# Paired-block mixer stage: recurrence chain cut into per-step pieces, with ScalarE and VectorE put in written order

A Trainium2 kernel in Tile, reviewed for correctness before it was run.

## The reference

~~~python
import math
import jax, jax.numpy as jnp
from jax import lax
import numpy as np
D_MODEL = 1024
BATCH = 1
SEQ = 2048
DEPTH = 1
HEAD_DIM = 64
CONV_WIDTH = D_MODEL // 2
CONV_GROUPS = CONV_WIDTH // HEAD_DIM
CONV_K = 3
LRU_WIDTH = D_MODEL
LRU_HEADS = LRU_WIDTH // HEAD_DIM
LRU_CONV_K = 4
LRU_C = 8.0
MIX_WIDTH = CONV_WIDTH + LRU_WIDTH
IN_COLS = 3 * CONV_WIDTH + 2 * LRU_WIDTH
D_FF = 4 * D_MODEL
EPS = 1e-6
kernel_name = "hymba_style_shortconv_rglru_block"
def rmsnorm(x, g):
    xf = x.astype(jnp.float32)
    y = xf * lax.rsqrt(jnp.mean(xf * xf, axis=-1, keepdims=True) + EPS)
    return (y * g.astype(jnp.float32)).astype(x.dtype)
def causal_dwconv(x, w):
    k_len = w.shape[0]
    s = x.shape[1]
    xp = jnp.pad(x, ((0, 0), (k_len - 1, 0), (0, 0)))
    y = w[0] * xp[:, 0:s]
    for k in range(1, k_len):
        y = y + w[k] * xp[:, k:k + s]
    return y
def block_diag_linear(x, w, b):
    bt, s, _ = x.shape
    xh = x.reshape(bt, s, LRU_HEADS, HEAD_DIM)
    y = jnp.einsum('bshi,hij->bshj', xh, w).reshape(bt, s, LRU_WIDTH)
    return y + b
def rg_lru(x, w_a, b_a, w_x, b_x, lam):
    r = jax.nn.sigmoid(block_diag_linear(x, w_a, b_a).astype(jnp.float32))
    i = jax.nn.sigmoid(block_diag_linear(x, w_x, b_x).astype(jnp.float32))
    log_a = -LRU_C * r * jax.nn.softplus(-lam.astype(jnp.float32))
    a = jnp.exp(log_a)
    mult = jnp.sqrt(-jnp.expm1(2.0 * log_a))
    bx = mult * (i * x.astype(jnp.float32))
    def combine(lhs, rhs):
        a1, b1 = lhs
        a2, b2 = rhs
        return a1 * a2, a2 * b1 + b2
    _, h = lax.associative_scan(combine, (a, bx), axis=1)
    return h.astype(x.dtype)
def setup_inputs(seed: int = 0) -> dict:
    key = jax.random.key(seed)
    ks = jax.random.split(key, 20)
    L = DEPTH
    nrm = jax.random.normal
    x = nrm(ks[0], (BATCH, SEQ, D_MODEL), jnp.float32)
    norm_mix_g = 1.0 + 0.02 * nrm(ks[1], (L, D_MODEL), jnp.float32)
    w_in = nrm(ks[2], (L, D_MODEL, IN_COLS), jnp.float32) * D_MODEL ** -0.5
    conv_w = nrm(ks[3], (L, CONV_K, CONV_WIDTH), jnp.float32) * CONV_K ** -0.5
    rnn_conv_w = nrm(ks[4], (L, LRU_CONV_K, LRU_WIDTH), jnp.float32) * LRU_CONV_K ** -0.5
    rnn_conv_b = 0.01 * nrm(ks[5], (L, LRU_WIDTH), jnp.float32)
    w_a = nrm(ks[6], (L, LRU_HEADS, HEAD_DIM, HEAD_DIM), jnp.float32) * HEAD_DIM ** -0.5
    b_a = 0.01 * nrm(ks[7], (L, LRU_WIDTH), jnp.float32)
    w_x = nrm(ks[8], (L, LRU_HEADS, HEAD_DIM, HEAD_DIM), jnp.float32) * HEAD_DIM ** -0.5
    b_x = 0.01 * nrm(ks[9], (L, LRU_WIDTH), jnp.float32)
    a_c = jax.random.uniform(ks[10], (L, LRU_WIDTH), jnp.float32, 0.9, 0.999)
    s = a_c ** (1.0 / LRU_C)
    lru_lambda = jnp.log(s) - jnp.log1p(-s)
    g_norm_conv = 1.0 + 0.02 * nrm(ks[11], (L, CONV_WIDTH), jnp.float32)
    g_norm_rnn = 1.0 + 0.02 * nrm(ks[12], (L, LRU_WIDTH), jnp.float32)
    w_out = nrm(ks[13], (L, MIX_WIDTH, D_MODEL), jnp.float32) * MIX_WIDTH ** -0.5
    norm_mlp_g = 1.0 + 0.02 * nrm(ks[14], (L, D_MODEL), jnp.float32)
    w_mlp_in = nrm(ks[15], (L, D_MODEL, D_FF), jnp.float32) * D_MODEL ** -0.5
    w_mlp_out = nrm(ks[16], (L, D_FF, D_MODEL), jnp.float32) * D_FF ** -0.5
    final_norm_g = 1.0 + 0.02 * nrm(ks[17], (D_MODEL,), jnp.float32)
    return {"x": x, "norm_mix_g": norm_mix_g, "w_in": w_in, "conv_w": conv_w,
            "rnn_conv_w": rnn_conv_w, "rnn_conv_b": rnn_conv_b,
            "w_a": w_a, "b_a": b_a, "w_x": w_x, "b_x": b_x,
            "lru_lambda": lru_lambda, "g_norm_conv": g_norm_conv,
            "g_norm_rnn": g_norm_rnn, "w_out": w_out, "norm_mlp_g": norm_mlp_g,
            "w_mlp_in": w_mlp_in, "w_mlp_out": w_mlp_out,
            "final_norm_g": final_norm_g}
def reference(x, norm_mix_g, w_in, conv_w, rnn_conv_w, rnn_conv_b, w_a, b_a,
              w_x, b_x, lru_lambda, g_norm_conv, g_norm_rnn, w_out,
              norm_mlp_g, w_mlp_in, w_mlp_out, final_norm_g):
    split_pts = [CONV_WIDTH, 2 * CONV_WIDTH, 3 * CONV_WIDTH,
                 3 * CONV_WIDTH + LRU_WIDTH]
    for l in range(DEPTH):
        h = rmsnorm(x, norm_mix_g[l])
        u = jnp.einsum('bsd,dc->bsc', h, w_in[l])
        gate_b, gate_c, v, x_r, g = jnp.split(u, split_pts, axis=-1)
        y_conv = gate_b * causal_dwconv(gate_c * v, conv_w[l])
        xr = causal_dwconv(x_r, rnn_conv_w[l]) + rnn_conv_b[l]
        y_rnn = rg_lru(xr, w_a[l], b_a[l], w_x[l], b_x[l], lru_lambda[l])
        y_rnn = y_rnn * jax.nn.gelu(g)
        y = jnp.concatenate([rmsnorm(y_conv, g_norm_conv[l]),
                             rmsnorm(y_rnn, g_norm_rnn[l])], axis=-1)
        x = x + jnp.einsum('bsc,cd->bsd', y, w_out[l])
        h = rmsnorm(x, norm_mlp_g[l])
        z = jnp.square(jax.nn.relu(jnp.einsum('bsd,df->bsf', h, w_mlp_in[l])))
        x = x + jnp.einsum('bsf,fd->bsd', z, w_mlp_out[l])
    return rmsnorm(x, final_norm_g)
_drawn_inputs = setup_inputs
def setup_inputs(seed=0):
    import zlib
    import numpy as np
    out = dict(_drawn_inputs(seed))
    spreads = {}
    factors = {'b_a': 28.086,
     'b_x': 21.869,
     'g_norm_conv': 82.129,
     'g_norm_rnn': 62.939,
     'norm_mlp_g': 13.776,
     'final_norm_g': 23.358}
    for name, (base, spread) in spreads.items():
        noise = np.random.default_rng([zlib.crc32(name.encode()), seed]).standard_normal(out[name].shape)
        drawn = base * np.exp(spread * noise) if base else spread * noise
        out[name] = __import__('jax').numpy.asarray(drawn.astype(out[name].dtype))
    for name, factor in factors.items():
        out[name] = (out[name] * factor).astype(out[name].dtype)
    return out
~~~

## The kernel before

This version passed the check below.

Parts that the change does not touch are left out, as marked.

~~~python
from contextlib import ExitStack
import concourse.bass as bass
import concourse.tile as tile
from concourse import mybir
from concourse._compat import with_exitstack
from concourse.masks import make_identity
F32 = mybir.dt.float32
F32R = mybir.dt.float32r
AF = mybir.ActivationFunctionType
ALU = mybir.AluOpType
MUL, ADD, SUB, MAX = ALU.mult, ALU.add, ALU.subtract, ALU.max
P = 128
SEQ = 2048
D = 1024
KD = D // P
TB = 512
NB = SEQ // TB
NT = TB // P
NLRU = 8
NCONV = 4
COL_B, COL_C, COL_V, COL_X, COL_G = 0, 512, 1024, 1536, 2560
DFF = 4096
NS = DFF // 512
EPS = 1e-6
TSLOTS = 27
WSLOTS = 15
WARM = 6
AHEAD = 2
OUT_AHEAD = 2
# ... lines 30 to 32 left out
IN_AHEAD = 3
SOONER = 200
PERIOD = 4
BG_FROM = 14
BG_UNITS = 24
BG_STEPS = 2
ORDER = (1, 2, 6, 5, 7, 3, 4)
def KEEP(u, n):
    return 3 <= u < n + 3
ROWS = [
# ... lines 43 to 68 left out
):
    nc = tc.nc
    V = nc.vector
# ... lines 72 to 77 left out
    cp = ctx.enter_context(tc.tile_pool(name="cp", bufs=1))
    hp = ctx.enter_context(tc.tile_pool(name="hp", bufs=2))
    tp = ctx.enter_context(tc.tile_pool(name="tp", bufs=TSLOTS))
    wp = ctx.enter_context(tc.tile_pool(name="wp", bufs=WSLOTS))
    xp = ctx.enter_context(tc.tile_pool(name="xp", bufs=3))
    sp = ctx.enter_context(tc.tile_pool(name="sp", bufs=4))
    dp = ctx.enter_context(
        tc.tile_pool(name="dp", bufs=2, space=bass.MemoryType.DRAM)
    )
    psp = ctx.enter_context(
        tc.tile_pool(name="psp", bufs=4, space=bass.MemoryType.PSUM)
    )
    elsewhere = set()
    def temp(name, shape=(P, 2, TB), dt=F32):
        if name in elsewhere:
            return wp.tile(list(shape), dt, tag="w", name=name)
        return tp.tile(list(shape), dt, tag="t", name=name)
    def wtile(name, shape, dt=F32):
        return wp.tile(list(shape), dt, tag="w", name=name)
    def psum(name, shape=(P, 2, TB)):
        return psp.tile(list(shape), F32, tag="ps", name=name)
    def wide(name, extra):
        return xp.tile([P, 2, TB + extra], F32, tag="x", name=name)
    def small(name):
        return sp.tile([P, NT], F32, tag=name, name=name)
# ... lines 103 to 114 left out
    PAIRED = 2
    UNITS = ("x0", "g0", "x1", "c0", "g1", "x2", "v0", "g2", "x3", "b0", "g3", "c1", "v1", "b1")
    COLS = dict(x=COL_X, g=COL_G, c=COL_C, v=COL_V, b=COL_B)
# ... lines 118 to 126 left out
    NU = len(UNITS) + 6
    cache = {}
    def put_by(u, tiles):
        cache[units[u][0]] = []
        for part in tiles:
            row = []
            for t in part:
                d = dp.tile(list(t.shape), F32, name="d_w")
# ... lines 135 to 140 left out
    def load_tiles(srcs, shape, name, new):
# ... lines 142 to 146 left out
        return tiles
    def split_into(hi, lo, src, lo_engine=None):
        nc.scalar.copy(hi, src)
        return (lo_engine or V).tensor_tensor(lo, src, hi.bitcast(F32), SUB).ins
# ... lines 151 to 179 left out
    def take(nm, ahead=AHEAD, lo_engine=None):
# ... lines 181 to 191 left out
        return splits.pop(u)
    def passes(s, m):
        return [(s[0], m[0]), (s[0], m[1]), (s[1], m[0])]
    def mm_cols(ps, w, h, j, lo=0, hi=TB, ks=range(KD)):
        for k in ks:
            pl = passes(w, h)
# ... lines 198 to 206 left out
    def col_unit(nm, h, ahead=AHEAD):
# ... lines 208 to 217 left out
        return ps
    def mm_rows(ps, y, w, j, t, first, final):
        pl = passes(y, w)
        for i, (ys, ws) in enumerate(pl):
# ... lines 222 to 229 left out
    ident = cp.tile([P, P], F32, name="ident")
# ... lines 231 to 233 left out
    ones_r = cp.tile([P, P], F32R, name="ones_r")
# ... lines 235 to 260 left out
    def x_half(b, t, dh):
        return xt[b, t // 2, dh][:, t % 2, :]
    def gain(src):
        g = temp("gain", (P, D))
        nc.sync.dma_start(g, src[None, :].broadcast_to([P, D]))
# ... lines 266 to 277 left out
    def keep_gates():
        for t in gates[:2]:
            d = dp.tile([P, NLRU, P], F32, name="d_gate")
# ... lines 281 to 292 left out
    prm = cp.tile([P, nrows], F32, name="prm")
# ... lines 294 to 309 left out
    warm = cp.tile([P, 1], F32, name="warm")
# ... lines 311 to 332 left out
    HALF = [slice(0, 512), slice(512, D)]
    def norm_tile(b, t, g):
# ... lines 335 to 345 left out
        return xs, root
    def squares(b, ts):
        s2 = [small("s2_%d" % i)[:, : len(ts)] for i in range(2)]
        for i in range(2):
# ... lines 350 to 379 left out
    def new_h():
        return (
            hp.tile([P, KD, TB], F32R, tag="h", name="h_hi"),
            hp.tile([P, KD, TB], F32R, tag="h", name="h_lo"),
        )
    def to_h(xs, h, t, parts=1):
        ps = psum("tps", (P, KD, P))
        for k in range(KD):
# ... lines 388 to 465 left out
    split_unit(3)
    def par(nm, i):
        return prm[:, off[nm] + i : off[nm] + i + 1]
    lam = prm[:, off["lru_lambda"] : off["lru_lambda"] + 8]
    L8 = [P, NLRU]
    sp4 = cp.tile(L8, F32, name="sp4")
    sp8 = cp.tile(L8, F32, name="sp8")
    l_neg = cp.tile(L8, F32, name="l_neg")
    l_u = cp.tile(L8, F32, name="l_u")
    def softplus_begin():
        l_abs = cp.tile(L8, F32, name="l_abs")
# ... lines 477 to 479 left out
    def softplus_end():
        l_d, l_w, l_w2, l_s = (cp.tile(L8, F32, name="l_" + n) for n in ("d", "w", "w2", "s"))
# ... lines 482 to 494 left out
    halo = cp.tile([P, NLRU, 3], F32, name="halo")
    haloc = cp.tile([P, NCONV, 2], F32, name="haloc")
    state = cp.tile([P, NLRU, 1], F32, name="state")
    nc.gpsimd.memset(halo, 0.0)
    nc.gpsimd.memset(haloc, 0.0)
    nc.gpsimd.memset(state, 0.0)
    def split_y(y, nm, c0):
        hi = temp("y_hi", dt=F32R)
        lo = temp("y_lo", dt=F32R)
# ... lines 504 to 509 left out
        return (hi, lo)
    def add_sq(acc, y, q):
        made_at["sq"] = nc.scalar.activation(q, y, AF.Square).ins
        if acc is None:
            return q
        V.tensor_add(acc, acc, q)
        return acc
    def fold(acc):
        V.tensor_add(acc[:, 0, :], acc[:, 0, :], acc[:, 1, :])
    def stats(acc, n, nm, ps=None):
        if ps is None:
            ps = psum("sps", (P, NT))
# ... lines 522 to 534 left out
    def lru_take(pr, psx, row=None):
# ... lines 536 to 543 left out
        return xr_in
    def lru_conv(pr, xr_in):
        c0 = 2 * pr
        xr = temp("xr")
# ... lines 548 to 566 left out
        return xr
    def lru_split(xr):
        xr_hl = (temp("xr_hi", dt=F32R), temp("xr_lo", dt=F32R))
        made_at["xr_lo"] = split_into(*xr_hl, xr)
        return xr_hl
    def lru_gelu(pr, h, row=None):
# ... lines 573 to 579 left out
        return s
    def lru_gates(pr, xr, xr_hl, gs):
        c0 = 2 * pr
        r = temp("r")
# ... lines 584 to 609 left out
        return r, gi, v, gs
    def lru_scan(pr, st, acc):
        c0 = 2 * pr
        r, gi, v, s = st
# ... lines 614 to 624 left out
        return (v, acc) if s is None else lru_out(v, s, acc)
    def lru_out(v, s, acc):
        V.tensor_mul(s, v, s)
        return s, add_sq(acc, s, v)
    def conv_c(pr, h, row2=None):
# ... lines 630 to 635 left out
        return gc
    def conv_v(pr, h, gc, row=None):
        c0 = 2 * pr
        psv = col_unit("v%d" % pr, h)
# ... lines 640 to 646 left out
        return u, cv[:, :, 0:TB]
    def conv_taps(c0, cv):
        u = temp("u")
        for j in range(2):
# ... lines 651 to 661 left out
        return u
    def conv_b(pr, h, acc, uq):
        u, q = uq
        psb = col_unit("b%d" % pr, h)
        V.tensor_mul(u, psb, u)
        return u, add_sq(acc, u, q)
    def spill(nm, t):
        d = dp.tile(list(t.shape), F32, name="d_" + nm)
        made_at["sp"] = nc.sync.dma_start(d, t).ins
        return d
    def refill(nm, d):
        t = temp(nm, tuple(d.shape))
        made_at["sp"] = nc.sync.dma_start(t, d).ins
        return t
    def split_new(src, new, nm, lo_engine=None):
        shape = list(src.shape)
        hi = new(nm + "_hi", shape, F32R)
# ... lines 679 to 681 left out
    class Up:
        def __init__(self, s, by_act=False):
            self.s = s
            self.by_act = by_act
# ... lines 686 to 714 left out
        def multiply(self, i, H):
# ... lines 716 to 729 left out
            for j in range(2):
                for k in range(4):
                    for n, (ws, hs) in enumerate(pl):
# ... lines 733 to 739 left out
                        )
        def drain(self, i, Z):
            def snap(ps):
                t = temp("snap")
                nc.scalar.copy(t, ps)
                return t
            def square(t):
                if self.s < 3 or self.by_act:
                    nc.scalar.activation(t, t, AF.Relu)
# ... lines 749 to 787 left out
    class Down:
        def __init__(self, s):
            self.s = s
            self.ready = {}
# ... lines 792 to 845 left out
        def multiply_last(self, after):
# ... lines 847 to 850 left out
            for t in (0, 2, 1, 3):
# ... lines 852 to 862 left out
                after(t, self.x[t // 2][:, t % 2, :])
        def drain(self, i, b):
            def add(b, dh, ps):
                for th in range(2):
                    V.tensor_add(xt[b, th, dh], ps[th], xt[b, th, dh])
# ... lines 868 to 881 left out
    class Finish:
        def __init__(self, b, dh):
            self.b, self.dh = b, dh
            self.ss = [small("fs_%d" % i) for i in range(2)]
            self.rs = small("fs_r")
        def square(self, t, dh, junk):
            nc.scalar.activation(
                junk, x_half(self.b, t, dh), AF.Square, accum_out=self.ss[dh][:, t : t + 1]
            )
        def first(self):
            self.g = gain(final_norm_g)
            self.junk = temp("sq")
# ... lines 894 to 897 left out
            V.tensor_scalar(self.ss[self.dh], self.ss[self.dh], 1.0 / D, EPS, MUL, ADD)
        def add(self, t, ps):
            dh = 1 - self.dh
            if ps is not None:
# ... lines 902 to 926 left out
        def rows(self, t0, n):
            dh = 1 - self.dh
            for t in range(t0, t0 + n):
# ... lines 930 to 936 left out
                nc.sync.dma_start(outf[r0 : r0 + P, HALF[dh]], xv)
        def tiles(self, other):
            held = []
            def end(t):
# ... lines 941 to 954 left out
    bcs = [cp.tile([P, TB], F32, name="bcs%d" % i) for i in range(2)]
    factors = {}
    nxt = {}
    def next_part(b, n, ps=None):
# ... lines 959 to 961 left out
        if n < 4:
# ... lines 963 to 971 left out
            for k in range(2):
                c = 2 * th + k
                nc.scalar.activation(
                    r[:, k], r[:, k], AF.Square, accum_out=nxt["s2"][dh][:, c : c + 1]
                )
        elif n == 4:
# ... lines 978 to 980 left out
        elif n == 8:
            nc.scalar.copy(bcs[b == NB - 1], spread(nxt["diag"], NT, ps))
    def next_scale(b, q):
        scale_rows(xtt[b, q], 2 * q, bcs[b == NB - 1], 2)
    def next_h():
        nxt["h"] = new_h()
    def next_split(b, q, lo_engine=None):
        ks = slice(2 * q, 2 * q + 2)
        split_into(nxt["h"][0][:, ks], nxt["h"][1][:, ks], xtt[b, q], lo_engine)
    def mixers(b, h, early=None):
        def part(n):
            next_part(b + 1, n)
            if b + 1 == PAIRED:
                next_part(b + 2, n)
        accA = accB = None
        ysB, ysA = [None] * 4, [None] * 2
        row = row2 = None
        if b == 0:
            row, row2 = (row0[:, j : j + 1, :].broadcast_to([P, 2, TB]) for j in range(2))
        xr = lru_conv(0, lru_take(0, col_unit("x0", h), row))
        if early:
            early()
        xs = lru_split(xr)
        if b == 0:
            with tc.issue_after(made_at["xr_lo"]):
                split_gates(gate_raw)
                softplus_begin()
                softplus_end()
        gs = lru_gelu(0, h, row)
        x_in = lru_take(1, col_unit("x1", h), row)
        gc = conv_c(0, h, row2)
        part(0)
        part(1)
        st = lru_gates(0, xr, xs, gs)
        xr = lru_conv(1, x_in)
        ysB[0], accB = lru_scan(0, st, accB)
        xs = lru_split(xr)
        gs = lru_gelu(1, h, row)
        x_in = lru_take(2, col_unit("x2", h), row)
        part(2)
        part(3)
        u = conv_v(0, h, gc, row)
        st = lru_gates(1, xr, xs, gs)
        xr = lru_conv(2, x_in)
        ysB[1], accB = lru_scan(1, st, accB)
        xs = lru_split(xr)
        gs = lru_gelu(2, h, row)
        x_in = lru_take(3, col_unit("x3", h), row)
        part(4)
        ysA[0], accA = conv_b(0, h, accA, u)
        st = lru_gates(2, xr, xs, gs)
        xr = lru_conv(3, x_in)
        ysB[2], accB = lru_scan(2, st, accB)
        xs = lru_split(xr)
        gs = lru_gelu(3, h, row)
        gc = conv_c(1, h, row2)
        st = lru_gates(3, xr, xs, gs)
        ysB[3], accB = lru_scan(3, st, accB)
        fold(accB)
        part(6)
        load_x(b)
        yB = split_y(ysB[0], "g_norm_rnn", 0)
        u = conv_v(1, h, gc, row)
        y1 = split_y(ysB[1], "g_norm_rnn", 2)
        ysA[1], accA = conv_b(1, h, accA, u)
        return ysA, [yB, y1] + ysB[2:], accA, accB
    def conv_stats(acc):
        fold(acc)
        return stats(acc, 512, "A")
    HALVES = {
        "x0": ("x0", "x1"), "x1": ("x2", "x3"), "g0": ("g0", "g1"), "g1": ("g2", "g3"),
        "c": ("c0", "c1"), "v": ("v0", "v1"), "b": ("b0", "b1"),
    }
    PORDER = ("x0", "g0", "x1", "g1", "c", "v", "b")
    sums_of = {}
    in_mlp = []
    def prepare_sums():
        tt = V.tensor_tensor
        W = [P, 4, 256]
        def load(nm, f, k):
            t = xp.tile(W, F32, tag="x", name="w_in") if in_mlp else temp("w_in", W)
            unit = HALVES[nm][f]
            nc.sync.dma_start(t, src_col(w_in, COLS[unit[0]] + 256 * int(unit[1]))[0][k])
            return t
        def split(src):
            hi = temp("sum_hi", W, F32R)
            split_into(hi, src.bitcast(F32R), src)
            return hi
        def put(nm, i, hi, src):
            row = []
            for t in (hi.bitcast(F32), src):
                d = dp.tile(W, F32, name="d_sum")
                nc.sync.dma_start(d, t)
                row.append(d)
            sums_of[nm, i] = row
        for nm in PORDER:
            a11, a21 = load(nm, 0, 0), load(nm, 1, 0)
            yield
            a22 = load(nm, 1, 1)
            yield
            s3 = temp("s3", W)
            tt(s3, a11, a21, SUB)
            tt(a21, a21, a22, ADD)
            yield
            tt(a11, a21, a11, SUB)
            hi = split(s3)
            yield
            put(nm, 7, hi, s3)
            a12 = load(nm, 0, 1)
            hi = split(a21)
            yield
            put(nm, 5, hi, a21)
            tt(a12, a12, a11, SUB)
            yield
            hi = split(a11)
            yield
            put(nm, 6, hi, a11)
            hi = split(a12)
            yield
            put(nm, 3, hi, a12)
            yield
    def step():
        with tc.issue_after(made_at["sp"]):
            next(background, None)
    class In(Up):
        def load(self, i):
            if (self.s, i) in sums_of:
                ds = sums_of[self.s, i]
            else:
                f, k = {1: (0, 0), 2: (0, 1), 4: (1, 1)}[i]
                ds = [part[k] for part in cache[HALVES[self.s][f]]]
            row = []
            for d, nm in zip(ds, ("w_hi", "w_lo")):
                t = wtile(nm, (P, 4, 256), F32R)
                nc.sync.dma_start(t.bitcast(F32), d)
                row.append(t)
            self.ready[i] = tuple(row)
    def mixers2(b, H, rest):
        elsewhere.update(("xr", "xr_hi", "xr_lo", "r", "gi", "gc", "bq"))
        ins = {nm: In(nm) for nm in PORDER}
        seq = [(nm, i) for nm in PORDER[:2] for i in ORDER[:2]]
        seq += [(nm, i) for nm in PORDER[:2] for i in ORDER[2:]]
        seq += [(nm, i) for nm in PORDER[2:] for i in ORDER]
        last = PORDER[-1]
        x_in, begun, v_of, s_of, gc, us = {}, {}, {}, {}, {}, {}
        accA, accB = [], []
        yA = [[None] * 2 for _ in range(2)]
        yB = [[None] * 4 for _ in range(2)]
        def begin(pr, n):
            xr = lru_conv(pr, x_in.pop((pr, n)))
            with tc.issue_after(made_at["gx"]):
                begun[pr, n] = xr, lru_split(xr)
        def chain(pr, n):
            xr, xs = begun.pop((pr, n))
            st = lru_gates(pr, xr, xs, None)
            v_of[pr, n], _ = lru_scan(pr, st, None)
        def add_rows(acc, n, y, q):
            made_at["sq"] = nc.scalar.activation(q, y, AF.Square).ins
            if not acc:
                acc.append(temp("acc"))
                acc.append([False] * 2)
            a = acc[0][:, n, :]
            if acc[1][n]:
                V.tensor_add(a, a, q[:, 0, :])
                V.tensor_add(a, a, q[:, 1, :])
            else:
                V.tensor_add(a, q[:, 0, :], q[:, 1, :])
                acc[1][n] = True
        def spill_y(y):
            d = dp.tile(list(y.shape), F32, name="d_y")
            with tc.issue_after(made_at["sq"]):
                nc.scalar.dma_start(d, y)
            return d
        def out(pr, n):
            v, s = v_of.pop((pr, n)), s_of.pop((pr, n))
            V.tensor_mul(s, v, s)
            add_rows(accB, n, s, v)
            yB[n][pr] = spill_y(s)
        def with_halo(t, hal, c0, n):
            m = hal.shape[2]
            nc.scalar.copy(t[:, :, 0:m], hal[:, c0 : c0 + 2, :])
            nc.gpsimd.tensor_copy(hal[:, c0 : c0 + 2, :], t[:, :, TB : TB + m])
        def new(kind, pr, n):
            if kind == "x":
                t = x_in[pr, n] = wide("xr_in", 3)
                return t[:, :, 3:]
            if kind == "g":
                t = s_of[pr, n] = temp("s")
            elif kind == "c":
                t = gc[pr, n] = temp("gc" if n else "gc0")
            elif kind == "v":
                t = x_in[pr, n] = wide("cv", 2)
                return t[:, :, 2:]
            else:
                t = x_in[pr, n] = temp("bq")
            return t
        def complete(kind, k, f, n, t, ps):
            pr = 2 * k + f
            if kind == "x":
                if t is None:
                    t = new(kind, pr, n)
                    nc.scalar.copy(t, ps)
                with_tail = [(pr, n)] if f == 0 or n == 0 else []
                if f == 1 and n == 0:
                    with_tail.append((pr, 1))
                for key in with_tail:
                    with_halo(x_in[key], halo, 2 * pr, n)
            elif kind == "g":
                if t is None:
                    t = new(kind, pr, n)
                    nc.scalar.activation(t, ps, AF.Gelu_apprx_tanh)
                else:
                    nc.scalar.activation(t, t, AF.Gelu_apprx_tanh)
            elif kind == "c":
                if t is None:
                    nc.scalar.copy(new(kind, pr, n), ps)
            elif kind == "v":
                g = gc.pop((pr, n))
                if t is None:
                    t = new(kind, pr, n)
                    V.tensor_mul(t, ps, g)
                else:
                    V.tensor_mul(t, t, g)
                keys = [(pr, n)] if f == 0 or n == 0 else []
                if f == 1 and n == 0:
                    keys.append((pr, 1))
                for key in keys:
                    cv = x_in.pop(key)
                    with_halo(cv, haloc, 2 * pr, n)
                    us[key] = conv_taps(2 * pr, cv)
            else:
                u = us.pop((pr, n))
                if t is None:
                    t = new(kind, pr, n)
                    V.tensor_mul(u, ps, u)
                else:
                    V.tensor_mul(u, t, u)
                add_rows(accA, n, u, t)
                yA[n][pr] = spill_y(u)
        def drain(p, kind, k, i):
            part = {1: (0, 0), 2: (0, 0), 6: (0, 1), 3: (0, 1), 5: (1, 1), 7: (1, 1)}
            if i == 4:
                complete(kind, k, 1, 0, None, p.x)
                return
            f, n = part[i]
            if i in (1, 6, 5):
                p.t[f, n] = new(kind, 2 * k + f, n)
                nc.scalar.copy(p.t[f, n], p.w if i == 5 else p.x)
            else:
                t = p.t[f, n]
                V.tensor_add(t, {2: p.y if i == 2 else None, 7: p.x, 3: p.w if i == 3 else None}[i], t)
                complete(kind, k, f, n, t, None)
        todo = {}
        def at(n, fn, *args):
            todo.setdefault(min(n, len(seq) - 1), []).append((fn, *args))
        for m in range(8):
            key, first = (m // 2, m % 2), PERIOD * (m + 1)
            at(first + PERIOD, chain, *key)
            at(first, begin, *key)
            at(first + PERIOD + 2, out, *key)
        for n in range(-IN_AHEAD, len(seq)):
            m = n + IN_AHEAD
            if m < len(seq):
                ins[seq[m][0]].load(seq[m][1])
            if n < 0:
                continue
            nm, i = seq[n]
            k = int(nm[1]) if nm[0] in "xg" else 0
            p = ins[nm]
            p.multiply(i, H)
            with tc.high_priority(SOONER):
                drain(p, nm[0], k, i)
            for fn, *args in todo.get(n, ()):
                fn(*args)
            rest(n)
            if nm == last and i == 7:
                ready = [split_y(refill("y", yB[0][pr]), "g_norm_rnn", 2 * pr) for pr in range(2)]
            if nm == last and i == 3:
                load_unit(cursor[0])
                load_x(b, (0,))
            if nm == last and i == 4:
                load_x(b, (1,))
        halves = [[acc[0][:, n : n + 1, :] for n in range(2)] for acc in (accA, accB)]
        return yA, [ready + yB[0][2:], yB[1]], *halves
    def w_out_rows(b, ysB, accB, during, late=None):
        po = [psum("po") for _ in range(NT)]
        held = []
        for pr in range(4):
            w = take("oB%d" % pr, ahead=1 if pr == 1 else OUT_AHEAD)
            y = ysB[pr]
            if pr < 2:
                y2 = ysB[pr + 2]
                if b >= PAIRED:
                    y2 = refill("y", y2)
                ysB[pr + 2] = split_y(y2, "g_norm_rnn", 2 * pr + 4)
            if pr > 1:
                during(pr)
            for t in range(NT):
                if pr < 2 and t == 3:
                    held.append((y, w))
                    continue
                for j in range(2):
                    mm_rows(po[t], y, w, j, t, pr == 0 and j == 0, pr == 3 and j == 1)
            if pr == 1 and late:
                late(po[3].rearrange("p h (k q) -> p (h k) q", q=P))
            if pr == 0 and b + 1 == PAIRED:
                next_part(b + 2, 8, po[3][:, 1, :])
            if pr == 1:
                if b + 1 <= PAIRED:
                    next_part(b + 1, 8, po[3][:, 0, :])
                rB = stats(accB, D, "B", po[3][:, 1, 0:NT])
                for n, (y, w) in enumerate(held):
                    during(n)
                    for j in range(2):
                        mm_rows(po[3], y, w, j, 3, n == 0 and j == 0, False)
        for t in range(NT):
            for dh in range(2):
                xv = x_half(b, t, dh)
                V.scalar_tensor_tensor(xv, po[t][:, dh], rB[:, t : t + 1], xv, MUL, ADD)
    def turn(xs, t, r, ps=None):
        if ps is None:
            ps = psum("tps", (P, KD, P))
        for k in range(KD):
            nc.tensor.transpose(ps[:, k, :], xs[:, k // 4, k % 4 * P : (k % 4 + 1) * P], ident)
        for q in range(4):
            nc.scalar.copy(r[q][:, :, t * P : (t + 1) * P], ps[:, 2 * q : 2 * q + 2, :])
    def w_out_conv(b, ysA, rA, ahead, after, held=1, between=None):
        gmlp = gain(norm_mlp_g[0])
        ws = [take("oA0", ahead=ahead), take("oA1", ahead=0)]
        ys = [
            y if isinstance(y, tuple) else split_y(y, "g_norm_conv", 2 * pr)
            for pr, y in enumerate(ysA)
        ]
        xs = []
        for t in range(NT):
            po = psum("po")
            for pr in range(2):
                for j in range(2):
                    mm_rows(po, ys[pr], ws[pr], j, t, pr == 0 and j == 0, pr == 1 and j == 1)
            if between and t == 1:
                between()
            for dh in range(2):
                xv = x_half(b, t, dh)
                V.scalar_tensor_tensor(xv, po[:, dh], rA[:, t : t + 1], xv, MUL, ADD)
            n_xs, root = norm_tile(b, t, gmlp)
            xs.append(n_xs)
            if t % 2:
                for dh in range(2):
                    keep_x[b, t // 2, dh] = spill("x2", xt[b, t // 2, dh])
            if t and t - 1 < NT - held:
                with tc.issue_after(root):
                    after(t - 1, xs[t - 1])
        return xs
    background = prepare_sums()
    keep_x = {}
    H = {}
# ... lines 1337 to 1346 left out
    def first_operands():
        r = []
        for i in (1, 2):
            w = hp.tile([P, 2, 4, TB], F32R, tag="h", name="H%d" % i)
            operand(i, [[w[:, n, 2 * q : 2 * q + 2] for q in range(2)] for n in range(2)])
            r.append(w)
        return r
    def split_first(ws, n, src):
        i, q = n // 2, n % 2
        ks = slice(2 * q, 2 * q + 2)
        split_into(ws[i][:, 0, ks], ws[i][:, 1, ks], src)
    def other_sums(r0, r1, t2, q):
        V.tensor_tensor(r0[q], r1[q], r0[q], SUB)
        V.tensor_tensor(t2[q], r1[2 + q], r0[q], SUB)
    def later_operands(n, r0, r1, t2):
        if n == 4:
            for q in range(2):
                V.tensor_tensor(r1[q], r1[2 + q], r1[q], SUB)
            split_pair(7, r1[:2])
        if n == 5:
            split_pair(3, r1[2:])
        if n == 6:
            for q in range(2):
                V.tensor_tensor(r0[2 + q], r0[2 + q], t2[q], SUB)
            split_pair(4, r0[2:])
    for b in range(0, NB, 2):
        if b < PAIRED:
            ysA, ysB, accA, accB = mixers(b, h)
            load_xt(b + 1)
            def during(pr):
                next_scale(b + 1, pr)
                if pr == 0:
                    next_h()
                next_split(b + 1, pr)
            w_out_rows(b, ysB, accB, during)
            raw0 = [temp("raw0") for _ in range(4)]
            xs = w_out_conv(b, ysA, conv_stats(accA), 2, lambda t, xs: turn(xs, t, raw0))
            h = nxt["h"]
            h0 = []
            keep_gates()
            def early():
                turn(xs[-1], NT - 1, raw0)
                h0.extend(spill("h0", r) for r in raw0)
            ysA, ysB, accA, accB = mixers(b + 1, h, early)
        else:
            xr0, xr1, xt2 = hs["r"]
            def rest(n):
                if n == 0:
                    half_gates(0)
                    split_pair(5, xr0[:2])
                if n == 22:
                    half_gates(1)
                later_operands(n + 3, xr0, xr1, xt2)
            with tc.manual_schedule(engines={nc.tensor.engine}):
                yA2, yB2, rA2, acc2 = mixers2(b, H, rest)
            elsewhere.clear()
            ysA = []
            def during(pr):
                if pr > 1:
                    ysA.append(split_y(refill("y", yA2[0][pr - 2]), "g_norm_conv", 2 * pr - 4))
            w_out_rows(b, yB2[0], acc2[0], during)
            ysB = [refill("y", d) for d in yB2[1][:2]]
            load_x(b + 1)
            raw0 = [temp("raw0") for _ in range(4)]
            ysB = [split_y(y, "g_norm_rnn", 2 * pr) for pr, y in enumerate(ysB)] + yB2[1][2:]
            xs = w_out_conv(b, ysA, stats(rA2[0], 512, "A"), 2, lambda t, xs: turn(xs, t, raw0))
            ysA = [refill("y", d) for d in yA2[1]]
            accA, accB = rA2[1], acc2[1]
        ups = [Up(s, b < PAIRED) for s in range(NS)]
        r0 = []
        r1 = []
        def during(pr):
            if pr == 0:
                r0.extend((refill("h0", d) for d in h0) if b < PAIRED else raw0)
                r1.extend(first_operands())
            split_first(r1, pr, r0[pr])
            if pr == 3:
                ups[0].load((0,))
        late = None
        if b >= PAIRED:
            late = lambda ps, xs=xs: turn(xs[-1], NT - 1, raw0, ps)
        w_out_rows(b + 1, ysB, accB, during, late)
        rA = conv_stats(accA) if b < PAIRED else stats(accA, 512, "A")
        r1 = [temp("r1") for _ in range(4)]
        t2 = [temp("T2") for _ in range(2)]
        h56 = []
        def rest(t, xs):
            turn(xs, t, r1)
            if t == 0:
                h56.extend((new_operand(6), new_operand(5)))
            sl = slice(t * P, (t + 1) * P)
            for q in range(2):
                t1 = r0[q][:, :, sl]
# ... lines 1440 to 1443 left out
        with tc.manual_schedule(engines={nc.tensor.engine}):
            xs = w_out_conv(b + 1, ysA, rA, 1, rest, 2)
            Z = {}
            in_mlp.append(b)
            seq = [(s, i) for s in range(3) for i in ORDER[:2]]
            seq += [(s, i) for s in range(3) for i in ORDER[2:]]
            seq += [(s, i) for s in range(3, NS) for i in ORDER]
            downs = [Down(s) for s in range(NS // 2)]
            for n in range(-LEAD1, len(seq)):
                m = n + LEAD1
                if m < len(seq):
                    ups[seq[m][0]].prepare(seq[m][1])
                m = n + SUMS1
                if 0 <= m < len(seq):
                    ups[seq[m][0]].sums(seq[m][1])
                if n == -LEAD1:
                    ups[1].load((0,))
                    ups[0].load((1,))
                if n < 0:
                    continue
                s, i = seq[n]
                ups[s].multiply(i, H)
                if s == NS - 1 and i in (3, 4):
                    downs[0].prepare(1, i - 3)
                ups[s].drain(i, Z)
                if n == 0:
                    ups[2].load((0,))
                if n < 2:
                    rest(NT - 2 + n, xs[NT - 2 + n])
                if n == 4:
                    ups[1].load((1,))
                later_operands(n, r0, r1, t2)
                if b < PAIRED and BG_FROM <= n < len(seq) - 9 and i != 3:
                    step()
                if i == 3 and s == 0:
# ... lines 1479 to 1481 left out
                if s == NS - 1:
                    if i in (1, 2):
# ... lines 1484 to 1486 left out
                        downs[0].load(i - 1, hp.tile([P, 4, 2, 512], F32, tag="h", name="w2_first"))
# ... lines 1488 to 1498 left out
            more = b + 2 < NB
            seq = [(s, i, a) for s in range(NS // 2) for i in ORDER for a in range(2)]
            fetched = 5
            for n in range(-LEAD2, len(seq)):
                m = n + LEAD2
                if m < len(seq):
                    s, i, a = seq[m]
                    if m > 1:
                        downs[s].prepare(i, a)
                    if i == 1 and s:
                        downs[s].sums(a)
                    if i == 2:
                        downs[s].last_sum(a)
                for at, bb, dh in ((1, b, 1), (3, b + 1, 1), (9, b + 1, 0)):
                    if n == at:
                        for th in range(2):
                            xt[bb, th, dh] = refill("x2", keep_x[bb, th, dh])
                if n < 0:
                    continue
                while fetched < min(n + LEAD2 + 3, len(seq)):
                    s, i, a = seq[fetched]
                    downs[s].fetch(i, a, Z)
                    fetched += 1
                s, i, a = seq[n]
                end = s == NS // 2 - 1
                if not (end and i == 4):
                    downs[s].multiply(i, a)
                    if a == 1:
                        downs[s].drain(i, b)
                elif a == 1:
                    downs[s].multiply_last(ends[1].tiles(ends[0]))
# ... lines 1530 to 1546 left out
                if end and (i, a) == (5, 0):
                    ends = [Finish(b, 0), Finish(b + 1, 1)]
                    ends[0].first()
                if end and (i, a) == (3, 1):
                    for t in range(NT):
                        ends[0].add(t, None)
                if end and (i, a) == (7, 1):
                    ends[1].first()
        if more:
            xr0, xr1 = ([xtt[b + 2 + n, q] for q in range(4)] for n in range(2))
# ... lines 1557 to 1561 left out
_INS = ["x", "w_in", "w_out", "norm_mlp_g", "w_mlp_in", "w_mlp_out", "final_norm_g",
        "x_t", "rows_t", "gate_w"]
_OUTS = [((1, 2048, 1024), "float32")]
def kernel(**inputs):
# ... lines 1566 to 1588 left out
    for name in _INS:
# ... lines 1590 to 1592 left out
        args.append(nc.dram_tensor(f"in_{name}_dram", a.shape, _mybir.dt.from_np(a.dtype), kind="ExternalInput").ap())
    for i, (shape, dtype) in enumerate(_OUTS):
        dt = _mybir.dt.from_np(_np.dtype(dtype))
        args.append(nc.dram_tensor(f"out_{i}_dram", shape, dt, kind="ExternalOutput").ap())
# ... lines 1597 to 1601 left out
~~~

## The change

The change cuts each LRU chain of the paired mixer into small pieces (convolution, split, gates, tanh, decay, scan, output, sum of squares) and assigns each piece to a step of the 49-step matrix-product sequence. ScalarE and VectorE join TensorE under `tc.manual_schedule`, so the written interleaving replaces the scheduler's priorities. Gelu calls are grouped by step, halo copies into the padded tiles move to GpSimd, and one gate tile moves to the `xp` pool. The aim is to evacuate PSUM on time while the recurrence work fills the gaps evenly.

~~~diff
--- before.py
+++ after.py
@@ -1120,23 +1120,20 @@
         ins = {nm: In(nm) for nm in PORDER}
         seq = [(nm, i) for nm in PORDER[:2] for i in ORDER[:2]]
         seq += [(nm, i) for nm in PORDER[:2] for i in ORDER[2:]]
         seq += [(nm, i) for nm in PORDER[2:] for i in ORDER]
-        last = PORDER[-1]
-        x_in, begun, v_of, s_of, gc, us = {}, {}, {}, {}, {}, {}
+        step_of = {key: n for n, key in enumerate(seq)}
+        x_in, v_of, s_of, gc, us = {}, {}, {}, {}, {}
         accA, accB = [], []
         yA = [[None] * 2 for _ in range(2)]
         yB = [[None] * 4 for _ in range(2)]
-        def begin(pr, n):
-            xr = lru_conv(pr, x_in.pop((pr, n)))
-            with tc.issue_after(made_at["gx"]):
-                begun[pr, n] = xr, lru_split(xr)
-        def chain(pr, n):
-            xr, xs = begun.pop((pr, n))
-            st = lru_gates(pr, xr, xs, None)
-            v_of[pr, n], _ = lru_scan(pr, st, None)
-        def add_rows(acc, n, y, q):
-            made_at["sq"] = nc.scalar.activation(q, y, AF.Square).ins
+        stt, ts, tt = V.scalar_tensor_tensor, V.tensor_scalar, V.tensor_tensor
+        todo = {}
+        def at(n, fn, *args):
+            todo.setdefault(min(n, len(seq) - 1), []).append((fn, *args))
+        def square(y, q):
+            return nc.scalar.activation(q, y, AF.Square).ins
+        def add_rows(acc, n, q):
             if not acc:
                 acc.append(temp("acc"))
                 acc.append([False] * 2)
             a = acc[0][:, n, :]
@@ -1147,51 +1144,140 @@
                 V.tensor_add(a, q[:, 0, :], q[:, 1, :])
                 acc[1][n] = True
         def spill_y(y):
             d = dp.tile(list(y.shape), F32, name="d_y")
-            with tc.issue_after(made_at["sq"]):
-                nc.scalar.dma_start(d, y)
+            nc.scalar.dma_start(d, y)
             return d
-        def out(pr, n):
-            v, s = v_of.pop((pr, n)), s_of.pop((pr, n))
-            V.tensor_mul(s, v, s)
-            add_rows(accB, n, s, v)
-            yB[n][pr] = spill_y(s)
+        class Chain:
+            def __init__(self, pr, n):
+                self.key, self.c0 = (pr, n), 2 * pr
+            def conv(self, j):
+                src = x_in[self.key] if j == 0 else x_in.pop(self.key)
+                if j == 0:
+                    self.xr = temp("xr")
+                c = self.c0 + j
+                o = self.xr[:, j, :]
+                ts(o, src[:, j, 0:TB], par("rnn_conv_w", c), par("rnn_conv_b", c), MUL, ADD)
+                for k in range(1, 4):
+                    stt(o, src[:, j, k : k + TB], par("rnn_conv_w", 8 * k + c), o, MUL, ADD)
+            def split(self):
+                self.hl = lru_split(self.xr)
+            def gates(self, j):
+                if j == 0:
+                    self.r, self.gi = temp("r"), temp("gi")
+                c = self.c0 + j
+                ps = psum("psri")
+                heads = (slice(0, 64), slice(64, P))
+                for i, (ws, xsrc) in enumerate(passes(gates[:2], self.hl)):
+                    for e, own in enumerate(heads):
+                        nc.tensor.matmul(
+                            ps[:, e, :],
+                            ws[own, c - gates[2], :],
+                            xsrc[own, j, :],
+                            start=i == 0,
+                            stop=i == 2,
+                        )
+                for e, own in enumerate(heads):
+                    other = heads[1 - e]
+                    nc.scalar.activation(
+                        self.r[own, j, :], ps[own, e, :], AF.Sigmoid, bias=par("b_a", c)[own]
+                    )
+                    nc.scalar.activation(
+                        self.gi[own, j, :], ps[other, e, :], AF.Sigmoid,
+                        bias=par("b_x_swapped", c)[other],
+                    )
+            def tanh(self):
+                self.v = temp("v")
+                for j in range(2):
+                    c = self.c0 + j
+                    nc.scalar.activation(
+                        self.v[:, j, :], self.r[:, j, :], AF.Tanh, scale=sp4[:, c : c + 1]
+                    )
+                V.tensor_mul(self.gi, self.gi, self.xr)
+            def decay(self):
+                r, v = self.r, self.v
+                for j in range(2):
+                    c = self.c0 + j
+                    nc.scalar.activation(r[:, j, :], r[:, j, :], AF.Exp, scale=sp8[:, c : c + 1])
+                stt(v, r, 1.0, v, ADD, MUL)
+                ts(r, v, 1.0, None, ADD)
+                stt(v, v, 2.0, v, ADD, MUL)
+            def scan(self):
+                v, c0 = self.v, self.c0
+                nc.scalar.activation(v, v, AF.Sqrt, scale=-1.0)
+                V.tensor_mul(self.gi, self.gi, v)
+                for j in range(2):
+                    V.tensor_tensor_scan(
+                        v[:, j, :], self.r[:, j, :], self.gi[:, j, :], state[:, c0 + j, :], MUL, ADD
+                    )
+                nc.gpsimd.tensor_copy(state[:, c0 : c0 + 2, :], v[:, :, TB - 1 : TB])
+                v_of[self.key] = v
+            def out(self):
+                pr, n = self.key
+                s, v = s_of.pop(self.key), v_of[self.key]
+                V.tensor_mul(s, v, s)
+                square(s, v)
+                yB[n][pr] = spill_y(s)
+            def add(self):
+                add_rows(accB, self.key[1], v_of.pop(self.key))
+        chains = [Chain(m // 2, m % 2) for m in range(8)]
+        for m, ch in enumerate(chains):
+            c = PERIOD * (m + 2)
+            for n, fn, *args in (
+                (c - 4, ch.conv, 0),
+                (c - 4 if m == 3 else c - 3, ch.conv, 1),
+                (c + 1, ch.gates, 1),
+                (c + 1, ch.tanh),
+                (c + 2, ch.decay),
+                (c + 5, ch.add),
+            ):
+                at(n, fn, *args)
+        for m, ch in enumerate(chains):
+            c = PERIOD * (m + 2)
+            todo.setdefault(c, []).insert(0, (ch.gates, 0))
+            todo.setdefault(c - 1, []).insert(0, (ch.split,))
+            at(c + 3, ch.scan)
+            todo.setdefault(c + 4, []).insert(1, (ch.out,))
+        def gelu(key):
+            nc.scalar.activation(s_of[key], s_of[key], AF.Gelu_apprx_tanh)
+        for n, key in ((4, (0, 0)), (14, (0, 1)), (14, (1, 1)), (27, (2, 0)), (30, (2, 1)), (30, (3, 1))):
+            at(n, gelu, key)
         def with_halo(t, hal, c0, n):
             m = hal.shape[2]
-            nc.scalar.copy(t[:, :, 0:m], hal[:, c0 : c0 + 2, :])
+            nc.gpsimd.tensor_copy(t[:, :, 0:m], hal[:, c0 : c0 + 2, :])
             nc.gpsimd.tensor_copy(hal[:, c0 : c0 + 2, :], t[:, :, TB : TB + m])
         def new(kind, pr, n):
             if kind == "x":
                 t = x_in[pr, n] = wide("xr_in", 3)
                 return t[:, :, 3:]
             if kind == "g":
                 t = s_of[pr, n] = temp("s")
             elif kind == "c":
-                t = gc[pr, n] = temp("gc" if n else "gc0")
+                if (pr, n) == (0, 0):
+                    t = gc[pr, n] = wide("gc_x", 0)
+                else:
+                    t = gc[pr, n] = temp("gc" if n else "gc0")
             elif kind == "v":
                 t = x_in[pr, n] = wide("cv", 2)
                 return t[:, :, 2:]
             else:
                 t = x_in[pr, n] = temp("bq")
             return t
-        def complete(kind, k, f, n, t, ps):
+        def complete(at_n, kind, k, f, n, t, ps):
             pr = 2 * k + f
+            keys = [(pr, n)] if f == 0 or n == 0 else []
+            if f == 1 and n == 0:
+                keys.append((pr, 1))
             if kind == "x":
                 if t is None:
                     t = new(kind, pr, n)
                     nc.scalar.copy(t, ps)
-                with_tail = [(pr, n)] if f == 0 or n == 0 else []
-                if f == 1 and n == 0:
-                    with_tail.append((pr, 1))
-                for key in with_tail:
+                for key in keys:
                     with_halo(x_in[key], halo, 2 * pr, n)
             elif kind == "g":
                 if t is None:
                     t = new(kind, pr, n)
                     nc.scalar.activation(t, ps, AF.Gelu_apprx_tanh)
-                else:
-                    nc.scalar.activation(t, t, AF.Gelu_apprx_tanh)
             elif kind == "c":
                 if t is None:
                     nc.scalar.copy(new(kind, pr, n), ps)
             elif kind == "v":
@@ -1200,45 +1286,38 @@
                     t = new(kind, pr, n)
                     V.tensor_mul(t, ps, g)
                 else:
                     V.tensor_mul(t, t, g)
-                keys = [(pr, n)] if f == 0 or n == 0 else []
-                if f == 1 and n == 0:
-                    keys.append((pr, 1))
                 for key in keys:
                     cv = x_in.pop(key)
                     with_halo(cv, haloc, 2 * pr, n)
-                    us[key] = conv_taps(2 * pr, cv)
+                    def taps(key=key, cv=cv):
+                        us[key] = conv_taps(2 * pr, cv)
+                    todo.setdefault(at_n, []).append((taps,))
             else:
                 u = us.pop((pr, n))
                 if t is None:
                     t = new(kind, pr, n)
                     V.tensor_mul(u, ps, u)
                 else:
                     V.tensor_mul(u, t, u)
-                add_rows(accA, n, u, t)
+                square(u, t)
                 yA[n][pr] = spill_y(u)
-        def drain(p, kind, k, i):
+                at(at_n + 1, add_rows, accA, n, t)
+        def drain(at_n, p, kind, k, i):
             part = {1: (0, 0), 2: (0, 0), 6: (0, 1), 3: (0, 1), 5: (1, 1), 7: (1, 1)}
             if i == 4:
-                complete(kind, k, 1, 0, None, p.x)
+                complete(at_n, kind, k, 1, 0, None, p.x)
                 return
             f, n = part[i]
             if i in (1, 6, 5):
                 p.t[f, n] = new(kind, 2 * k + f, n)
                 nc.scalar.copy(p.t[f, n], p.w if i == 5 else p.x)
             else:
                 t = p.t[f, n]
                 V.tensor_add(t, {2: p.y if i == 2 else None, 7: p.x, 3: p.w if i == 3 else None}[i], t)
-                complete(kind, k, f, n, t, None)
-        todo = {}
-        def at(n, fn, *args):
-            todo.setdefault(min(n, len(seq) - 1), []).append((fn, *args))
-        for m in range(8):
-            key, first = (m // 2, m % 2), PERIOD * (m + 1)
-            at(first + PERIOD, chain, *key)
-            at(first, begin, *key)
-            at(first + PERIOD + 2, out, *key)
+                complete(at_n, kind, k, f, n, t, None)
+        last = PORDER[-1]
         for n in range(-IN_AHEAD, len(seq)):
             m = n + IN_AHEAD
             if m < len(seq):
                 ins[seq[m][0]].load(seq[m][1])
@@ -1247,13 +1326,15 @@
             nm, i = seq[n]
             k = int(nm[1]) if nm[0] in "xg" else 0
             p = ins[nm]
             p.multiply(i, H)
-            with tc.high_priority(SOONER):
-                drain(p, nm[0], k, i)
-            for fn, *args in todo.get(n, ()):
+            drain(n, p, nm[0], k, i)
+            pieces = todo.pop(n, [])
+            for fn, *args in pieces:
                 fn(*args)
             rest(n)
+            for fn, *args in todo.pop(n, ()):
+                fn(*args)
             if nm == last and i == 7:
                 ready = [split_y(refill("y", yB[0][pr]), "g_norm_rnn", 2 * pr) for pr in range(2)]
             if nm == last and i == 3:
                 load_unit(cursor[0])
@@ -1396,9 +1477,11 @@
                     split_pair(5, xr0[:2])
                 if n == 22:
                     half_gates(1)
                 later_operands(n + 3, xr0, xr1, xt2)
-            with tc.manual_schedule(engines={nc.tensor.engine}):
+            with tc.manual_schedule(
+                engines={nc.tensor.engine, nc.scalar.engine, nc.vector.engine}
+            ):
                 yA2, yB2, rA2, acc2 = mixers2(b, H, rest)
             elsewhere.clear()
             ysA = []
             def during(pr):
~~~

## The check

The check is the build for the chip, then a run in the instruction-level simulator with its race detector on. The run must end, and the outputs must be finite and agree with the reference within bounds. The ways it can end:

A. it passes
B. a data race: two accesses to the same memory (SBUF, PSUM or DRAM) that nothing orders, a PSUM bank conflict among them
C. a semaphore race: a wait that different increments can meet, or an increment or clear that is not ordered with a wait and can change what the wait sees
D. deadlock or hang: instructions wait on each other for ever, whether the build finds the cycle, the simulator stops, or the run times out
E. NaN or inf turns up in an output or on the way
F. wrong values: finite, but they differ from the reference by more than the check allows
G. a read of memory that was never written or still holds another tile's data, or an access out of bounds
H. the build refuses the kernel: no space, an operand or instruction that the hardware rules do not allow, or a check of the builder such as low-precision accumulation
I. the chip stops the program with an error

## The review, before the run

**Ordering model.** Previously only TensorE kept program order, so a ScalarE copy waiting for a slot could be overtaken. Now `engines={nc.tensor.engine, nc.scalar.engine, nc.vector.engine}` fixes all three. Any slot wait on ScalarE or VectorE therefore holds up everything written later on that engine. Slot lifetimes become the main risk.

**Step numbers.** `seq` has 4 + 10 + 35 = 49 entries. The x0 products are at 0, 1, 4–8 and the g0 products at 2, 3, 9–13. The x1 products are at 14–20, g1 at 21–27, c at 28–34, v at 35–41 and b at 42–48. With `c = PERIOD * (m + 2)`, chain m starts its first convolution at c−4. The second is at c−3, or at c−4 for m = 3.

**Pool `xp`, tag "x", three slots.** `wide("xr_in", 3)` draws from it, and a slot returns only after `conv(1)`, the last reader.
- (0,0) is written at 0 and read last at 5. (0,1) is written at 4 and freed at 9. (1,1) is written at 5 and freed at 16.
- (1,0) is written at 8 and takes the slot of (0,0). It is freed at 13.
- (2,0) is written at 14 and (2,1) at 16. (3,1) is written at 17, after (1,1) was freed at 16, which is what the m = 3 exception provides.
- (3,0) is written at step 20, product 4, by `nc.scalar.copy(t, ps)` in `complete`. The three slots are held by (2,0), (2,1) and (3,1). Their last convolutions are at 21, 25 and 33.

So the ScalarE copy at step 20 needs chain 4's `conv(1)`, a VectorE piece of step 21. VectorE must first pass the pieces written ahead of it. `todo[21]` is chain 2 `add`, chain 3 `gates(1)`, chain 3 `tanh`, chain 4 `conv(1)`.

The first piece, `add_rows(accB, ...)`, reads `v` after `square(s, v)` from chain 2's `out` at step 20. That square runs on ScalarE behind the blocked copy, because `drain` precedes the pieces. The `V.tensor_mul(self.gi, self.gi, self.xr)` in `tanh` likewise needs sigmoids that ScalarE issues after the copy.

The loop closes: ScalarE copy (20) → slot of (2,0) → VectorE `conv(1)` (21) → VectorE `add` (21) → ScalarE square (20) → ScalarE copy (20). No other slot of the tag can come free, since the remaining two are released later still. GpSimd halo copies cannot help, because they need the same slot. The old code had the same pressure, but ScalarE and VectorE could be reordered around it.

**Checked and found safe.**
- Halo order: (1,1) completes at 6 but its halo is taken at 8, after (1,0). The same rule serves x1 and v.
- `gc_x` at 28 would find the slot of (2,1), freed at 25. The cv tiles at 35–41 also fit, since `taps` runs in the same step as its halo.
- Gelu: each deferred call follows its addition: 3→4, 12→14, 11→14, 22→27, 26→30, 25→30. Each precedes its `out`.
- `half_gates(1)` at 22 follows chain 3's `gates(1)` at 21 and precedes chain 4's `gates(0)` at 24.
- State order per channel pair: the scan of (pr,0) is four steps before that of (pr,1).
- Inside `Chain.gates`, the name `gates` resolves to the enclosing list, since class scope is not visible in a method.
- PSUM tiles take two banks each, four in all. Gate tiles are drained by the two sigmoids before another pair is required.
- Numerics: the formulas are the tanh/exp form of the decay, and tile tracking still supplies every semaphore. No new unordered access is visible.

**Least trust:** `(c - 4 if m == 3 else c - 3, ch.conv, 1)` for m = 4, against the three-slot `xp` pool. Chain 4's convolutions would have to finish by step 19. The build's slot scheduling should find the cycle.

A 5%, B 1%, C 1%, D 87%, E 1%, F 2%, G 1%, H 2%, I 0%.

Forecast: D.

## The result

The version deadlocked.

~~~text
DeadlockException: Deadlock detected!
Tile xr_in_9496 (needed by I-9498, InstTensorCopy from kernel.py::1246) is waiting for a slot of tag 'x' of pool 'xp' (bufs=3); all of that tag's slots are held by xr_in_9241, xr_in_9319, xr_in_9376.
Tile up_9580 (needed by I-9581, InstMatmult from kernel.py::733) is waiting for a slot of tag 'ps' of pool 'psp' (bufs=4); all of that tag's slots are held by psri_9504, psri_9557, up_9216, up_9528.
If the tiles on a line above must be live at the same time, raise bufs= for their tag or give some of them another tag.
  line 1680, in kernel: with _tile.TileContext(nc) as tc:
~~~

## The repair

A later version passed the same check. Against the failing version:

~~~diff
--- before.py
+++ after.py
@@ -1205,44 +1205,52 @@
                 v, c0 = self.v, self.c0
                 nc.scalar.activation(v, v, AF.Sqrt, scale=-1.0)
                 V.tensor_mul(self.gi, self.gi, v)
                 for j in range(2):
                     V.tensor_tensor_scan(
                         v[:, j, :], self.r[:, j, :], self.gi[:, j, :], state[:, c0 + j, :], MUL, ADD
                     )
                 nc.gpsimd.tensor_copy(state[:, c0 : c0 + 2, :], v[:, :, TB - 1 : TB])
                 v_of[self.key] = v
+            def times(self):
+                s, v = s_of[self.key], v_of[self.key]
+                V.tensor_mul(s, v, s)
             def out(self):
                 pr, n = self.key
                 s, v = s_of.pop(self.key), v_of[self.key]
-                V.tensor_mul(s, v, s)
                 square(s, v)
                 yB[n][pr] = spill_y(s)
             def add(self):
                 add_rows(accB, self.key[1], v_of.pop(self.key))
         chains = [Chain(m // 2, m % 2) for m in range(8)]
-        for m, ch in enumerate(chains):
-            c = PERIOD * (m + 2)
-            for n, fn, *args in (
-                (c - 4, ch.conv, 0),
-                (c - 4 if m == 3 else c - 3, ch.conv, 1),
-                (c + 1, ch.gates, 1),
-                (c + 1, ch.tanh),
-                (c + 2, ch.decay),
-                (c + 5, ch.add),
-            ):
-                at(n, fn, *args)
-        for m, ch in enumerate(chains):
-            c = PERIOD * (m + 2)
-            todo.setdefault(c, []).insert(0, (ch.gates, 0))
-            todo.setdefault(c - 1, []).insert(0, (ch.split,))
-            at(c + 3, ch.scan)
-            todo.setdefault(c + 4, []).insert(1, (ch.out,))
+        for at_n in range(PERIOD, PERIOD * 11):
+            m, phase = divmod(at_n, PERIOD)
+            def put(m, name, *args):
+                if 0 <= m < len(chains):
+                    at(at_n, getattr(chains[m], name), *args)
+            if phase == 0:
+                put(m - 3, "times")
+                put(m - 1, "conv", 0)
+                if m in (4, 5):
+                    put(m - 1, "conv", 1)
+                put(m - 2, "gates", 0)
+                put(m - 3, "out")
+            elif phase == 1:
+                put(m - 3, "add")
+                if m not in (4, 5):
+                    put(m - 1, "conv", 1)
+                put(m - 2, "gates", 1)
+                put(m - 2, "tanh")
+            elif phase == 2:
+                put(m - 2, "decay")
+            else:
+                put(m - 1, "split")
+                put(m - 2, "scan")
         def gelu(key):
             nc.scalar.activation(s_of[key], s_of[key], AF.Gelu_apprx_tanh)
         for n, key in ((4, (0, 0)), (14, (0, 1)), (14, (1, 1)), (27, (2, 0)), (30, (2, 1)), (30, (3, 1))):
             at(n, gelu, key)
         def with_halo(t, hal, c0, n):
             m = hal.shape[2]
             nc.gpsimd.tensor_copy(t[:, :, 0:m], hal[:, c0 : c0 + 2, :])
             nc.gpsimd.tensor_copy(hal[:, c0 : c0 + 2, :], t[:, :, TB : TB + m])
         def new(kind, pr, n):
~~~

## Which parts matter

Each of these was run through the same check:

- only the part of the repair at lines 1214 to 1214 (from `def out(self):`) of the failing version: deadlocked, as before
- only the part of the repair at lines 1217 to 1217 (from `V.tensor_mul(s, v, s)`) of the failing version: deadlocked, as before
- the repair without its part at lines 1217 to 1217 (from `V.tensor_mul(s, v, s)`) of the failing version: gave wrong values ("output 0 (1, 2048, 1024): relative error 6.674e-01 (under 2e-2 is asked for); farthest at (0, 1096, 81): 55.7032356262207 for -71.83351135253906")
- the repair without its part at lines 1223 to 1239 (from `for m, ch in enumerate(chains):`) of the failing version: deadlocked, as before

## Why

**The fault.** `xp` has three slots for tag "x" (`bufs=3`). The slot of an `xr_in` tile returns only after the `Chain.conv(1)` that reads the tile. The failing version puts chain 4's `conv(1)` at step 21, through `(c - 4 if m == 3 else c - 3, ch.conv, 1)` with c = 24. It also fixes the written order of ScalarE and VectorE with `tc.manual_schedule`.

**Order in the code.** Unit x1 occupies steps 14 to 20, in the order 1, 2, 6, 5, 7, 3, 4.

- Steps 14, 16 and 17 create the `xr_in` tiles of (2,0), (2,1) and (3,1). Their last reads are written at steps 21, 25 and 33.
- Step 20, `drain`: `complete` creates the tile of (3,0). It writes `nc.scalar.copy(t, ps)` and then the GpSimd halo copy, which is line 1246.
- Step 20, pieces: chain 3 `gates(0)`, chain 4 `conv(0)`, chain 2 `out`. The last puts `square(s, v)` on ScalarE.
- Step 21, pieces: chain 2 `add`, chain 3 `gates(1)`, chain 3 `tanh`, chain 4 `conv(1)`.

The waiter is written at step 20, and the read that frees its slot at step 21. VectorE must run `add` before that `conv(1)`. `add` reads the result of the step 20 square. ScalarE has that square behind the step 20 copy, and the copy needs the slot. The multiply in `tanh` closes a second ring through the sigmoids.

**The message.** `xr_in_9496` is (3,0), and its three holders are the tiles of steps 14, 16 and 17. The earlier fourth tile, (1,0) at step 8, is ruled out: the read that frees (0,0) is written at step 5, ahead of it. There the next unit's first PSUM tile dates from step 2, whereas `up_9528` is numbered after `psri_9504`.

The PSUM line is a consequence. `psri_9504` and `psri_9557` await sigmoids of steps 20 and 21, and `up_9528`, by its number the first tile of g1, is first read by the step 21 copy. `up_9216` fits x1's running `p.x`, last read by the step 20 copy; that is inferred, since the body of `multiply` is partly left out. TensorE stops at step 22.

**The repair.** The rewritten schedule (lines 1223 to 1239) is the cure: without it the kernel deadlocks as before. Its decisive line, by reading, is `if m in (4, 5):` with `put(m - 1, "conv", 1)`. At step 20, m is 5, so chain 4's `conv(1)` joins `conv(0)` there. VectorE reaches it after `times` and `conv(0)`, which need no ScalarE work written after the copy. The slot of (2,0) then comes free and the ring is gone. This is a real cure.

The version before the change also read both halves in one piece at step 20 (`begin`, first = 20), written after `chain` of (1,1), with ScalarE and VectorE not yet pinned.

The `times` method (line 1214) deadlocks when it is the only change. So does deleting `V.tensor_mul(s, v, s)` from `out` (line 1217). These two belong together. With `times` scheduled and the old multiply kept, the build went through and s was multiplied by v twice, which gives the relative error of 6.674e-01. The deletion is needed for right values and has no part in the deadlock.

**Smallest repair (not run):** `c - 4 if m in (3, 4) else c - 3`. Step 20 becomes `gates(0)`, `conv(0)`, `out`, `conv(1)`, and VectorE again waits on nothing behind the copy.

**Not settled.** No run separates the `m in (4, 5)` line from the other reorderings in the rewritten schedule, or shows whether the one-line change meets another ring later. A fourth `xp` slot, which the message suggests, was not run, and the free space is not shown.

## On a chip

The build finds the cycle, so no program reaches a chip. If the same order and slots were laid down, the engines would wait for ever: the Trainium skill's "Debugging Trainium Hangs" lists an unsatisfiable set of dependencies or semaphore waits as a cause of kernel hangs. That the ring lies in the instruction order rests on the code and the tool message.

## The review in hindsight

The review was right in letter and in cause. The deciding step was to write out the lifetime of each `xr_in` tile against `bufs=3`, and then to list `todo[21]` in its written order. That gave the loop "ScalarE copy (20) → slot of (2,0) → VectorE `conv(1)` (21) → VectorE `add` (21) → ScalarE square (20)". The report's holders and waiter match it. It also saw that the GpSimd halo copies need the same slot; one of them is the instruction the report names.

One statement is wrong: "Chain 4's convolutions would have to finish by step 19." The passing repair places both in step 20, after the copy in the text. VectorE is a separate engine and has to reach `conv(1)` without needing work that waits behind the copy. The order of `todo[20]`, where `conv(0)` of chain 4 needs no ScalarE work written behind the copy, would have shown this.

"The old code had the same pressure" holds. The old `begin` read the tile at step 20, one step earlier, but it was written after `chain` of (1,1), whose VectorE work needs sigmoids written behind the copy. By reading, the old written order would have closed a ring too if pinned, so the review was right to credit the freedom to reorder.

## What to carry to other kernels

When a change pins more engines to their written order, list for each full pool the write that needs a slot, the last read that frees one, and everything written between them on both engines. If the freeing read stands behind work that needs an instruction queued behind the blocked write, and no other slot can come free, the build deadlocks. Splitting a consumer into pieces spread over steps can move the release of its input, so recount the slots at every step. When a calculation moves to a new piece, check that the old copy is gone: here the duplicate built and ran, and gave wrong values.
